# A change to a kernel

A Trainium2 kernel in raw Bass. Each change is traced through the code before it is run; then its result is given, and at the end why.

## The inputs

From the reference program:

~~~python
D_MODEL = 1024
BATCH = 1
SEQ = 512
DEPTH = 2
HEAD_DIM = 64
NSA_HEADS = 16
NSA_GROUPS = 2
NSA_HPG = NSA_HEADS // NSA_GROUPS
NSA_WIDTH = NSA_HEADS * HEAD_DIM
CMP_BLOCK = 32
CMP_STRIDE = 16
CMP_HIDDEN = 2 * HEAD_DIM
SEL_BLOCK = 64
SEL_TOPK = 8
WINDOW = 512
SEL_Q_BLOCK = 64
FOX_HEADS = 16
FOX_WIDTH = FOX_HEADS * HEAD_DIM
Q_BLOCK = 128
ROPE_THETA = 10000.0
RMS_EPS = 1e-6
NEG_INF = -1e30
FORCED_SCORE = 1e4
SPLITS = (
    NSA_WIDTH,
    3 * 2 * NSA_GROUPS * HEAD_DIM,
    3 * NSA_HEADS,
    NSA_WIDTH,
    FOX_WIDTH,
    FOX_WIDTH,
    FOX_WIDTH,
    FOX_HEADS,
    FOX_WIDTH,
    2 * D_MODEL,
)
IN_COLS = sum(SPLITS)
kernel_name = 'nsa_fox_gated_hybrid'
_drawn_inputs = setup_inputs
def setup_inputs(seed: int = 0) -> dict:
    key = jax.random.key(seed)
    ks = jax.random.split(key, 14)
    f32 = jnp.float32
    def nrm(k, shape, scale):
        return jax.random.normal(k, shape, f32) * scale
    return {
        'x': nrm(ks[0], (BATCH, SEQ, D_MODEL), 1.0),
        'norm_g': 1.0 + nrm(ks[1], (DEPTH, D_MODEL), 0.01),
        'w_in': nrm(ks[2], (DEPTH, D_MODEL, IN_COLS), D_MODEL ** -0.5),
        'b_forget': jax.random.uniform(ks[3], (DEPTH, FOX_HEADS), f32, 1.0, 5.0),
        'cmp_pe_k': nrm(ks[4], (DEPTH, CMP_BLOCK, HEAD_DIM), 0.1),
        'cmp_w1_k': nrm(ks[5], (DEPTH, CMP_BLOCK * HEAD_DIM, CMP_HIDDEN), (CMP_BLOCK * HEAD_DIM) ** -0.5),
        'cmp_w2_k': nrm(ks[6], (DEPTH, CMP_HIDDEN, HEAD_DIM), CMP_HIDDEN ** -0.5),
        'cmp_pe_v': nrm(ks[7], (DEPTH, CMP_BLOCK, HEAD_DIM), 0.1),
        'cmp_w1_v': nrm(ks[8], (DEPTH, CMP_BLOCK * HEAD_DIM, CMP_HIDDEN), (CMP_BLOCK * HEAD_DIM) ** -0.5),
        'cmp_w2_v': nrm(ks[9], (DEPTH, CMP_HIDDEN, HEAD_DIM), CMP_HIDDEN ** -0.5),
        'w_proj_nsa': nrm(ks[10], (DEPTH, NSA_WIDTH, D_MODEL), NSA_WIDTH ** -0.5),
        'w_proj_fox': nrm(ks[11], (DEPTH, FOX_WIDTH, D_MODEL), FOX_WIDTH ** -0.5),
        'w_out': nrm(ks[12], (DEPTH, D_MODEL, D_MODEL), D_MODEL ** -0.5),
        'final_g': 1.0 + nrm(ks[13], (D_MODEL,), 0.01),
    }
def setup_inputs(seed=0):
    import zlib
    import numpy as np
    out = dict(_drawn_inputs(seed))
    spreads = {}
    factors = {'norm_g': 8.0,
     'cmp_pe_k': 8.0,
     'cmp_w1_k': 2.826,
     'cmp_w2_k': 2.778,
     'cmp_pe_v': 4.951,
     'final_g': 5.485}
    for name, (base, spread) in spreads.items():
        noise = np.random.default_rng([zlib.crc32(name.encode()), seed]).standard_normal(out[name].shape)
        drawn = base * np.exp(spread * noise) if base else spread * noise
        out[name] = __import__('jax').numpy.asarray(drawn.astype(out[name].dtype))
    for name, factor in factors.items():
        out[name] = (out[name] * factor).astype(out[name].dtype)
    return out
~~~

## The kernel

This version passes the check below. Parts that the changes do not touch are left out, as marked.

~~~python
from contextlib import ExitStack
import numpy as np
import concourse.bass as bass
from concourse import mybir
F32 = mybir.dt.float32
F32R = mybir.dt.float32r
ALU = mybir.AluOpType
ACT = mybir.ActivationFunctionType
AX_X = mybir.AxisListType.X
P = 128
T = 512
D = 1024
# ... lines 13 to 36 left out
C_ZB = C_F + HEADS
C_RA = C_ZB + D
C_RB = C_RA + D
IN_COLS = C_RB + D
KV_UNITS = [(C_KV, P), (C_KV + P, P), (C_G, 3 * HEADS), (C_F, HEADS),
            (C_KV + 2 * P, P), (C_QA, P), (C_KV + 4 * P, P), (C_KV + 3 * P, P), (C_KV + 5 * P, P), (C_ZA, P)]
U_VALUES, U_CYCLE, U_MERGE, U_OUT, U_ALL = 9, 18, 56, 88, 96
V_CHUNKS = 4
CYCLE_UNITS = 5
# ... lines 46 to 57 stand in the diff
    level = 0.0
    while sum(max(0.0, level - b) for b in busy) < total:
        level += 0.05
    cum, done = [], 0.0
    for b in busy:
        done += max(0.0, level - b)
# ... lines 64 to 71 stand in the diff
    def __init__(self, last=False):
        self.last = last
# ... lines 74 to 81 stand in the diff
        for s, cost in ((1, 2.0), (5, 2.0), (10, 1.0), (18, 1.0)):
            busy[s] += cost
        if last:
            busy = [b + 0.8 if KEY_SLOT <= s < CYCLE_STEPS else b for s, b in enumerate(busy)]
        self.cum = spread(24 * CYCLE_UNITS, busy)
        self.begin, self.end = {}, []
        for u in range(CYCLE_UNITS):
            first = next(s for s in range(self.slots) if self.cum[s] > 24 * u)
            self.begin.setdefault(first, []).append(u)
            self.end.append(next(s for s in range(self.slots) if self.cum[s] >= 24 * u + 24))
    @staticmethod
    def score_cost(n):
# ... lines 94 to 97 left out
    def turn_cost(n):
        return (0.5, 1.0, 1.5, 2.0)[NSA_ORDER[n % 8][1] if n < 16 else n % QT]
    @staticmethod
    def value_cost(n):
        return 5.6 if (n % 8 in (4, 7) if n < 16 else n % QT == QT - 1) else 0.0
class Cycle:
    def __init__(self, l, i, g, first=False, last=False, next_g=None):
        self.l, self.i, self.g, self.first, self.last = l, i, g, first, last
        self.next_g = g if next_g is None else next_g
        self.plan = Plan(last)
        self.first_unit = l * U_ALL + U_CYCLE + CYCLE_UNITS * i
        self.nsa, self.fox = Pair(True, l, i, g), Pair(False, l, i, g)
    def unit(self, u):
        return divmod(self.first_unit + u, 2)
    def step(self, s):
        if s < 0:
            return None if self.first else (Pair(False, self.l, self.i - 1, self.g), 8 + s)
        if s < 16:
            return self.nsa, s
        if s < CYCLE_STEPS:
            return self.fox, s - 16
        return None if self.last else (Pair(True, self.l, self.i + 1, self.next_g), s - CYCLE_STEPS)
class Pair:
    def __init__(self, nsa, l, i, group):
        self.nsa, self.l, self.i, self.g = nsa, l, i, group
        self.steps = 16 if nsa else 8
        self.b = 0 if nsa else 1
        self.s0 = l * S_ALL + CYCLE_STEPS * i + (0 if nsa else 16)
# ... lines 126 to 128 left out
    def at(self, s):
        if not self.nsa:
            return divmod(s, QT)
        a, qt = NSA_ORDER[s % 8]
        return 2 * (s // 8) + a, qt
    def starts(self, s):
        return s % 8 in (0, 2) if self.nsa else s % QT == 0
    def ends(self, s):
        return s % 8 in (4, 7) if self.nsa else s % QT == QT - 1
# ... lines 138 to 148 left out
def bass_trunk(nc, x, norm_g, w_in, b_forget, pe_k, w1_k, w2_k, pe_v, w1_v, w2_v, w_nsa, w_fox,
               w_out, final_g, rope_c, rope_s, out):
    ctx = ExitStack()
    with ctx:
        scope = [ctx]
        def sb(name, shape, dt=F32):
            return scope[-1].enter_context(nc.sbuf_tensor(name, shape, dt))
# ... lines 156 to 158 left out
            return ctx.enter_context(nc.semaphore(name))
        kcb = sb("kcb", [P, GROUPS, 2 * N_PAD])
        gates = sb("gates", [P, QT, 3 * HEADS])
        gains = sb("gains", [P, GAINS + PLACES])
        norm_small = sb("norm_small", [P, 2 * QT])
        squared, rstd_t = norm_small[:, 0:QT], norm_small[:, QT:2 * QT]
        small = sb("small", [P, 8])
        b_f, past_first = small[:, 0:DEPTH], small[:, DEPTH:DEPTH + 1]
        early_mean = small[:, QT:2 * QT]
# ... lines 168 to 174 stand in the diff
        w_raw = sb("w_raw", [P, 2, KT, P])
        w_hi = sb("w_hi", [P, 2, KT, P], F32R)
        w_lo = sb("w_lo", [P, 2, KT, P], F32R)
        cosT = sb("cosT", [P, T])
        sinT = sb("sinT", [P, T])
        causal = sb("causal", [P, T])
        cmp_mask = sb("cmp_mask", [P, QT, 2, N_PAD])
        ident = sb("ident", [P, P])
        ones = sb("ones", [P, P])
        q_nsa = sb("q_nsa", [P, 2, T], F32R)
        q_fox = sb("q_fox", [P, 2, 2, T], F32R)
        v_raw = sb("v_raw", [P, T])
        vcb = sb("vcb", [P, GROUPS, 2, P], F32R)
        with ExitStack() as own_place:
            scope.append(own_place)
            y_all = [sb(f"y_all{n}", [P, PAIRS, T]) for n in range(2)]
            scope.pop()
        with ExitStack() as own_place:
            scope.append(own_place)
            v_all = sb("v_all", [P, 2, PAIRS, T], F32R)
            scope.pop()
        with ExitStack() as own_place:
            scope.append(own_place)
# ... lines 198 to 200 left out
        with ExitStack() as own_place:
            scope.append(own_place)
# ... lines 203 to 213 left out
        sb("place_of_y_and_m", [P, 2, KT, T])
        with ExitStack() as own_place:
            scope.append(own_place)
            xT = sb("xT", [P, KT, T])
            scope.pop()
        with ExitStack() as own:
            scope.append(own)
            v_pair = sb("v_pair", [P, 2, 2, QT, 2 * HD], F32R)
            o_low = sb("o_low", [HD, 2, T])
# ... lines 223 to 229 stand in the diff
            kk_lo = sb("kk_lo", [P, 2, 2, T], F32R)
            q_raw = sb("q_raw", [P, T])
            q_swap = sb("q_swap", [P, T])
            q_rope = sb("q_rope", [P, T])
            z_silu = sb("z_silu", [P, 2, T])
            z_th = sb("z_th", [P, T])
            qk_raw = sb("qk_raw", [P, T])
            pc = sb("pc", [P, 2 * QT, N_PAD])
            pc_t = sb("pc_t", [P, T], F32R)
# ... lines 239 to 242 left out
        with ExitStack() as own:
            scope.append(own)
# ... lines 245 to 255 left out
        with ExitStack() as own:
            scope.append(own)
# ... lines 258 to 261 left out
            yt_lo.append(sb("yt_lo1", [P, KT, T], F32R))
            m_sum = [sb("m_sum", [P, T]), v_raw]
            scope.pop()
        with ExitStack() as own:
            scope.append(own)
# ... lines 267 to 280 left out
        scores = [psum(f"scores{n}", [P, T]) for n in range(2)]
# ... lines 282 to 284 left out
        x_banks = turned + scores
        x_places = turned + scores + [o_pair, misc] + turned
# ... lines 287 to 356 left out
        s_max = sem("s_max")
# ... lines 358 to 403 left out
        wo_view = w_out.rearrange("l (k p) c -> p l k c", p=P)
        kv_widths = [w for _, w in KV_UNITS]
        N_CONSTS = 12
        F_ROWS, F_OWN = slice(GF // 2, GF), slice(3 * HEADS, GF)
        def apart(eng):
            eng.nop(nofuse=True)
        def key_cols(qt):
            return P * (qt + 1)
        def cycles(l, body):
# ... lines 413 to 418 stand in the diff
        def values_banks(half):
            return (turned[0], turned[1], scores[1], scores[0]) if half == 0 else (acc[0], misc, o_pair, turned[0])
        def values_parts(half, t):
            first = 2 * HD * t
            bank = values_banks(half)[t][:, :].rearrange("p (i h c) -> p h i c", i=V_CHUNKS, h=2)
            if half == 0:
                return [(bank, v_all[:, :, 1:1 + V_CHUNKS, first:first + 2 * HD])]
            return [(bank[:, :, 0:V_CHUNKS - 1], v_all[:, :, 1 + V_CHUNKS:PAIRS, first:first + 2 * HD]),
                    (bank[:, :, V_CHUNKS - 1], v_last[:, :, first:first + 2 * HD])]
# ... lines 428 to 431 left out
        def own(h):
            return slice(HD * h, HD * h + HD)
        def other(h):
            return own(1 - h)
        def every_other(rows, odd):
            return pc_t[rows, :].rearrange("p (j r c) -> p r j c", j=QT // 2, r=2)[:, odd]
        def turned_pc(odd):
            return misc[own(odd), 0:2 * P].rearrange("p (j c) -> p j c", j=QT // 2)
        def late_out(u):
            return slice(P * (u - KT // 2), P * (u - KT // 2) + P)
        def x_late(h):
            return o_nat[:, 2 * h:2 * h + 2, LATE:D], scores[h][:, :].rearrange("p (q c) -> p q c", q=2)
# ... lines 444 to 455 left out
        def turned_tiles(s, qt):
            bank = turned[s % 2][:, 0:P * (qt + 1)]
            return bank if qt == 0 else bank.rearrange("p (k c) -> p k c", k=qt + 1)
        block = ctx.enter_context(nc.Block())
        @block.sync
        def _(sp):
            def load(src, l, col, width, half, par, free=None):
                sp.wait_ge(w_lo_done, 2 * half + par + 1 if free is None else free)
                apart(sp)
                sp.dma_start(w_raw[:, par:par + 1, :, 0:width],
                             src[:, bass.ds(l, 1), :, bass.ds(col, width)]).then_inc(w_landed[par], 16)
# ... lines 467 to 486 left out
            for l in range(DEPTH):
# ... lines 488 to 493 left out
                for to, n in ((gf_raw[:, :, 0:3 * HEADS], 2), (gf_raw[:, :, 3 * HEADS:GF], 3)):
                    col, width = KV_UNITS[n]
                    sp.dma_start(to.unsqueeze(1), w_view[:, bass.ds(l, 1), :, bass.ds(col, width)]
# ... lines 497 to 540 left out
        def _(pool):
            pool.memset(ident[:, :], 0.0).then_inc(consts, 1)
            pool.memset(ones[:, :], 1.0).then_inc(consts, 1)
            pool.wait_ge(consts, 2)
            pool.affine_select(out=ident[:, :], in_=ident[:, :], compare_op=ALU.not_equal, fill=1.0,
# ... lines 546 to 596 left out
            def gate_output(pair):
                pool.wait_ge(o_read, 2 * pair.r + 3)
                apart(pool)
                pool.wait_ge(z_done, pair.r + 2)
                apart(pool)
                y = y_all[0 if pair.nsa else 1][:, bass.ds(pair.i, 1), :]
                pool.tensor_tensor(y, y, z_silu[:, pair.b:pair.b + 1, :], ALU.mult).then_inc(y_mul, 1)
# ... lines 604 to 608 left out
                pool.wait_ge(rope_parts, 2 * (c + 1))
                apart(pool)
                pool.tensor_tensor(q_rope[:, :], q_rope[:, :], q_swap[:, :], ALU.add).then_inc(rope_done, 1)
            def bias_of(pair):
                pool.wait_ge(s_mm, pair.s0 - 15)
                apart(pool)
                for h in range(2):
                    first = HD * (1 - h)
                    pool.dma_start(kf_lo[first:first + 2, h, :],
# ... lines 618 to 626 stand in the diff
                    ins = pool.tensor_scalar(p, p, row_inv[:, ring:ring + 1], None, ALU.mult)
                else:
                    gate = gates[:, qt, bass.ds(2 * pair.i + HEADS * branch + h, 1)]
                    ins = pool.tensor_scalar(p, p, row_inv[:, ring:ring + 1], gate, ALU.mult, ALU.mult)
                ins.then_inc(s_scaled, 1)
            def body(cycle):
                plan, l, i = cycle.plan, cycle.l, cycle.i
                todo = {}
                def at(slot, what):
                    todo.setdefault(slot, []).append(what)
                at(0, lambda: bias_of(cycle.fox))
                at(2, lambda: compressed_shift(cycle.nsa.m))
# ... lines 639 to 645 stand in the diff
                    at(plan.end[2] + 4, lambda: q_sin(l * 10 + 3 + i))
                    at(plan.end[2] + 5, lambda: q_sum(l * 10 + 3 + i))
                for s in range(max([plan.slots] + [k + 1 for k in todo])):
                    if s < plan.slots and s - LAG_SCALE < CYCLE_STEPS and cycle.step(s - LAG_SCALE):
                        scale_step(*cycle.step(s - LAG_SCALE))
                    for what in todo.get(s, []):
                        what()
            for l in range(DEPTH):
                if l == 0:
# ... lines 655 to 673 left out
                for h in range(2):
                    pool.memset(kf_lo[other(h), h, :].bitcast(F32), 0.0).then_inc(pads, 1)
# ... lines 676 to 688 left out
        def _(act):
            elsewhere = [0]
            def split_hi(half, par, width=P, wait=True):
# ... lines 692 to 694 left out
                act.activation(w_hi[:, par, :, 0:width], w_raw[:, par, :, 0:width],
# ... lines 696 to 719 left out
            def q_round(heads, waits, src=q_rope):
                for s, value in waits:
                    act.wait_ge(s, value)
                for h in heads:
                    ins = act.activation(q_nsa[own(h), h, :], src[own(h), :], ACT.Copy)
                if 1 in heads:
                    ins.then_inc(part_hi_done, 1)
            def qf_round(waits):
                for s, value in waits:
                    act.wait_ge(s, value)
                for h in range(2):
                    ins = act.activation(q_fox[own(h), h, :, :],
                                         qk_raw[own(h), :].unsqueeze(1).broadcast_to([HD, 2, T]), ACT.Copy)
                ins.then_inc(part_hi_done, 1)
            def kf_round(waits, heads=(0, 1)):
                for s, value in waits:
                    act.wait_ge(s, value)
# ... lines 737 to 743 stand in the diff
            def k_round(src, places, waits):
                for s, value in waits:
                    act.wait_ge(s, value)
                for h, (b, stream) in enumerate(places):
                    for rows in (own(h), other(h)):
                        ins = act.activation(kk_hi[rows, b, stream, :], src[own(h), :], ACT.Copy)
                ins.then_inc(part_hi_done, 1)
            def v_round(n, to):
                act.wait_ge(v_turned, n + 1)
# ... lines 753 to 762 left out
            def body(cycle):
                plan, l, i, nsa, fox = cycle.plan, cycle.l, cycle.i, cycle.nsa, cycle.fox
                todo = {}
                def at(slot, what):
                    todo.setdefault(slot, []).append(what)
                for slot, units in plan.begin.items():
# ... lines 769 to 771 left out
                at(plan.end[0] + 2, lambda: qf_round([(qk_raw_done, qk + 1), (s_mm, nsa.s0 + 1)]))
                key = plan.end[1] + (1 if cycle.first else 0)
# ... lines 774 to 776 left out
                if not cycle.last:
                    for lag, what in ((2, lambda: swap_copy(c, (0, 1))),
                                      (3, lambda: swap_copy(c, (2, 3))),
                                      (6, lambda: q_round((0,), [(rope_done, c + 1), (s_mm, fox.s0 + 1)])),
                                      (7, lambda: q_round((1,), []))):
                        at(plan.end[2] + lag, what)
                z = 2 if cycle.last else 3
                at(plan.end[z] + 4, lambda: z_tanh_of(fox.r, 1))
                if not cycle.first:
# ... lines 786 to 794 stand in the diff
                    a, qt = pair.at(s)
                    act.wait_ge(s_turned, pair.s0 + s + 1)
                    if pair.starts(s) and not (cycle.first and pair.nsa and a < 2):
                        act.wait_ge(pv_mm, pair.a0 + a - 1)
                    act.activation(pt_tiles(pt_hi, a, qt), turned_tiles(s, qt), ACT.Copy)\
                        .then_inc(pt_hi_done, 1)
                def lower_half(pair, h):
                    act.wait_ge(pv_mm, pair.a0 + pair.steps // QT // 2 * (h + 1))
                    act.activation(o_low[:, h, :], o_pair[HD:2 * HD, :], ACT.Copy, scale=0.5).then_inc(o_low_done, 1)
# ... lines 804 to 812 stand in the diff
                    at(plan.end[3] + 3, lambda: gate_tanh(l, 0, 0))
                if cycle.first:
                    at(2, lambda: z_tanh_of(2 * PAIRS * l, 0))
                m = nsa.m
                def cmp_exponent():
                    act.wait_ge(cmp_pool, 3 * m + 1)
                    act.activation(pc[:, :, :], pc[:, :, :], ACT.Exp, scale=SCALE).then_inc(cmp_exp, 1)
                def cmp_copy():
                    act.wait_ge(cmp_turned, m + 1)
                    for odd in range(2):
                        ins = act.activation(every_other(own(0), odd), turned_pc(odd), ACT.Copy)
                    ins.then_inc(cmp_pt_hi, 1)
                at(3, cmp_exponent)
                at(7, cmp_copy)
# ... lines 827 to 833 stand in the diff
                        what()
            act.dma_start(gain_rows[0:KT * DEPTH, :], norm_g.rearrange("l (k p) -> (l k) p", p=P)).then_inc(gains_landed, 16)
            act.dma_start(gain_rows[KT * DEPTH:GAINS, :], final_g.rearrange("(k p) -> k p", p=P)).then_inc(gains_landed, 16)
            for a, pe in ((0, pe_k), (1, pe_v)):
                first = P - PLACES + a * DEPTH * CJ
                act.dma_start(gain_rows[first:first + DEPTH * CJ, :], pe.rearrange("l (j a) d -> (l j) (a d)", a=2)
                              ).then_inc(places_landed, 16)
            act.wait_ge(consts, 2)
            table_of_sqrt()
# ... lines 843 to 877 left out
            for l in range(DEPTH):
# ... lines 879 to 881 left out
                def compression_source(a):
                    act.wait_ge(c_raw_done, 2 * l + a + 1)
                    for g in range(GROUPS):
                        for par in range(2):
                            src = c_raw[own(g), a, :].rearrange("d (m a) -> d a m", a=2)
                            ins = act.activation(c_src[own(par), a, g, :], src[:, par, :], ACT.Copy)
# ... lines 888 to 908 left out
                act.activation(f_b[F_ROWS, :], f_b[F_ROWS, :], ACT.Exp, scale=-1.0).then_inc(f_exp, 1)
# ... lines 910 to 1055 left out
        def _(dve):
            def split_lo(half, par, width=P):
                dve.wait_ge(w_hi_done, 2 * half + par + 1)
                dve.tensor_tensor(w_lo[:, par, :, 0:width], w_raw[:, par, :, 0:width],
                                  w_hi[:, par, :, 0:width], ALU.subtract).then_inc(w_lo_done, 1)
# ... lines 1061 to 1084 left out
            def diagonals(n):
                for qt in range(QT):
                    ins = dve.tensor_scalar(rstd_diag[:, qt, :], ident[:, :], rstd_t[:, qt:qt + 1], None, ALU.mult)
# ... lines 1088 to 1090 left out
            def raw_of(half, par, c, waits, to=q_raw, bank=None):
# ... lines 1092 to 1094 left out
                scaled(to[:, :], acc[par][:, :] if bank is None else bank).then_inc(raw_done, 1)
# ... lines 1096 to 1110 left out
            def q_rest(parts, src=q_rope):
                dve.wait_ge(part_hi_done, parts + 1)
                for h in range(2):
                    ins = dve.tensor_tensor(q_nsa[other(h), h, :], src[own(h), :], q_nsa[own(h), h, :],
                                            ALU.subtract)
                ins.then_inc(part_lo_done, 1)
            def qf_rest(parts):
                dve.wait_ge(part_hi_done, parts + 1)
                for h in range(2):
                    ins = dve.tensor_tensor(q_fox[other(h), h, 0, :], qk_raw[own(h), :], q_fox[own(h), h, 0, :],
                                            ALU.subtract)
                ins.then_inc(part_lo_done, 1)
            def kf_rest(parts, heads=(0, 1), m=None):
# ... lines 1124 to 1127 left out
                for h in heads:
                    ins = dve.tensor_tensor(kf_lo[own(h), h, :], qk_raw[own(h), :], kf_hi[own(h), h, :],
# ... lines 1130 to 1134 left out
            def k_rest(src, places, parts):
                dve.wait_ge(part_hi_done, parts + 1)
                for h, (b, stream) in enumerate(places):
                    for rows in (own(h), other(h)):
                        ins = dve.tensor_tensor(kk_lo[rows, b, stream, :], src[own(h), :],
                                                kk_hi[own(h), b, stream, :], ALU.subtract)
# ... lines 1141 to 1149 left out
            def body(cycle):
                plan, l, i, nsa, fox = cycle.plan, cycle.l, cycle.i, cycle.nsa, cycle.fox
                todo = {}
                def at(slot, what):
                    todo.setdefault(slot, []).append(what)
                parts = l * 26 + 3 + 3 * i
                qk = 2 * (l * PAIRS + i)
                z = 2 if cycle.last else 3
                for slot, units in plan.begin.items():
# ... lines 1159 to 1166 left out
                at(plan.end[0] + 1, lambda: qk_of(0))
                at(plan.end[0] + 3, lambda: qf_rest(parts))
                key = plan.end[1] + (1 if cycle.first else 0)
# ... lines 1170 to 1172 left out
                if not cycle.last:
                    c = l * 10 + 3 + i
                    at(plan.end[2] + 1, lambda: raw_of(*cycle.unit(2), c, [(rope_done, c), (cmp_s, nsa.m + 1)]))
                    at(plan.end[2] + 4, lambda: q_cos(l * 10 + 3 + i))
                    at(plan.end[2] + 8, lambda: q_rest(parts + 2))
                at(plan.end[z] + 2, lambda: z_raw_of(*cycle.unit(z), fox.r, 1))
                at(plan.end[z] + 5, lambda: z_silu_of(fox.r, 1))
                if not cycle.first:
                    late = max(0, Plan().end[4] + 1 - CYCLE_STEPS)
                    at(late, lambda: z_raw_of(*cycle.unit(-1), nsa.r, 0))
                    at(late + 3, lambda: z_silu_of(nsa.r, 0))
# ... lines 1184 to 1202 stand in the diff
                    dve.wait_ge(pt_hi_done, pair.s0 + s + 1)
                    dve.tensor_tensor(pt_tiles(pt_lo, a, qt), turned_tiles(s, qt), pt_tiles(pt_hi, a, qt),
                                      ALU.subtract).then_inc(pt_lo_done, 1)
                def head_output(pair, h):
                    dve.wait_ge(o_low_done, 2 * pair.r + h + 1)
                    y = y_all[0 if pair.nsa else 1][own(h), bass.ds(pair.i, 1), :]
                    dve.scalar_tensor_tensor(y, o_pair[0:HD, :].unsqueeze(1), 0.5, o_low[:, h:h + 1, :],
                                             ALU.mult, ALU.add).then_inc(o_read, 1)
# ... lines 1211 to 1219 stand in the diff
                m = nsa.m
                def cmp_top():
                    dve.wait_ge(cmp_s, m + 1)
                    flat = misc[:, 0:2 * QT * N_PAD].rearrange("p (a n) -> p a n", n=N_PAD)
                    mask = cmp_mask[:, :, :, :].rearrange("p q h n -> p (q h) n")
                    dve.tensor_tensor(pc[:, :, :], flat, mask, ALU.add).then_inc(cmp_dve, 1)
                    dve.wait_ge(cmp_dve, 4 * m + 1)
                    dve.tensor_reduce(pc_max[:, :], pc[:, :, :], AX_X, ALU.max).then_inc(cmp_dve, 1)
                def cmp_norm():
# ... lines 1229 to 1232 left out
                def cmp_rest():
                    dve.wait_ge(cmp_pt_hi, m + 1)
                    for odd in range(2):
                        ins = dve.tensor_tensor(every_other(own(1), odd), turned_pc(odd), every_other(own(0), odd),
# ... lines 1237 to 1239 left out
                at(4, cmp_norm)
                at(8, cmp_rest)
                if cycle.first:
                    at(3, lambda: z_silu_of(2 * PAIRS * l, 0))
                for s in range(max([plan.slots] + [k + 1 for k in todo])):
                    def step(lag):
                        now = s < plan.slots and s - lag < CYCLE_STEPS
                        return cycle.step(s - lag) if now else None
                    if step(LAG_SCALE):
# ... lines 1249 to 1255 stand in the diff
                        what()
            dve.memset(row_inv[:, 0:1], 0.0).then_inc(w_lo_done, 2)
            dve.memset(row_inv[:, 1:2], 0.0).then_inc(z_done, 1)
            dve.memset(row_sum[:, 1:2], 0.0).then_inc(z_raw_done, 1)
            dve.memset(row_inv[:, 2:3], 0.0).then_inc(y_mul, 2)
            dve.memset(row_inv[:, 3:4], 0.0).then_inc(m_part, 2)
            dve.memset(row_sum[:, 0:1], 0.0).then_inc(o_read, 1)
            def turned_x(k):
                dve.wait_ge(x_turned, k + 1)
# ... lines 1265 to 1291 left out
            for l in range(DEPTH):
# ... lines 1293 to 1338 left out
                raw_of(*kv(4), l * 10, [(rope_done, l * 10)] if l else [], bank=scores[0][:, :])
# ... lines 1340 to 1375 left out
                ck = scores[0][0:HD, 0:GROUPS * N_PAD].rearrange("d (g n) -> d g n", g=GROUPS)
                for h in range(2):
                    dve.tensor_scalar(kcb[own(h), :, N_PAD * h:N_PAD * h + N_PAD], ck, 0.5, None,
# ... lines 1379 to 1541 left out
        def _(pe):
# ... lines 1543 to 1550 left out
            def unit_piece(first, last, half, par, width=P, hi=None, lo=None, each_k=None, free=None, bank=None,
                           late_lo=False, place=None):
                for n in range(first, last):
# ... lines 1554 to 1568 left out
                    own_w = w[:, par, k, 0:width] if place is None else (u_lo if which == 2 else u_hi)[:, k, place]
                    ins = pe.matmul((bank or acc[par])[0:width, :], own_w, rhs,
# ... lines 1571 to 1573 left out
            def bank_read(cycle, u):
# ... lines 1575 to 1582 left out
                return (z_raw_done, r + 3) if cycle.last else (raw_done, l * 10 + 4 + i)
            def turn_v(n, src):
                pe.wait_ge(v_raw_done, n + 1)
                for kt in range(QT):
                    ins = pe.transpose(misc[:, P * kt:P * kt + P], src[:, P * kt:P * kt + P], ident[:, :])
                ins.then_inc(v_turned, 1)
            def body(cycle):
                plan, l, i, nsa, fox = cycle.plan, cycle.l, cycle.i, cycle.nsa, cycle.fox
                extra = {}
                def score_step(pair, s, parts=(0, 1)):
# ... lines 1593 to 1595 left out
                    bank, first = pair.score_place(s)
                    if first:
                        return
                    both = pair.nsa and qt == 0
# ... lines 1600 to 1608 left out
                    if 0 in parts and not (cycle.first and pair is nsa and s < 2):
                        pe.wait_ge(s_max, pair.s0 + s - (2 if pair.nsa and s % 8 == 3 else 1))
                    if both:
                        to = scores[bank][:, 0:2 * P].rearrange("p (s c) -> p s c", s=2)
                        k_hi, k_lo = kk_hi[:, pair.g, :, 0:P], kk_lo[:, pair.g, :, 0:P]
                    else:
                        to = scores[bank][:, 0:n]
# ... lines 1616 to 1620 left out
                    if 1 in parts:
                        pe.matmul(to, q_with, k_lo, start=False, stop=True).then_inc(s_mm, 2 if both else 1)
                def turn_step(pair, s, scored=None, ended=None):
                    qt = pair.at(s)[1]
                    if scored:
                        score_step(*scored, parts=(0,))
                    if ended:
                        value_narrow(*ended, 0)
                    pe.wait_ge(s_scaled, pair.s0 + s + 1)
                    if cycle.first and pair is nsa and s == 0:
                        pe.wait_ge(vf_lo_done, 2 * QT * (l + 1))
                    if not (cycle.first and pair is nsa and s < 2):
# ... lines 1633 to 1639 stand in the diff
                            score_step(*scored, parts=(1,))
                        if kt == 0 and ended:
                            value_narrow(*ended, 1)
                def value_step(pair, a):
                    h, stream, _ = pair.atts()[a]
                    per_head = pair.steps // QT // 2
                    first, last = a % per_head == 0, a % per_head == per_head - 1
                    pe.wait_ge(pt_lo_done, pair.s0 + pair.steps_to(a))
                    if first:
                        pe.wait_ge(o_read, 2 * pair.r + h + 1)
                    if cycle.first and pair is nsa and a == 0:
                        pe.wait_ge(cb_ready, CB_PARTS * (l + 1))
                    if a == 0 and pair.nsa:
                        pe.wait_ge(v_lo_done, 2 * l + 2)
                    for kt in range(QT - 1):
                        q0 = P * kt
                        v = v_pair[:, pair.g, stream, kt, :] if pair.nsa else fox_values(pair.i, stream, kt)
                        for m, pt in enumerate((pt_hi, pt_lo)):
                            pe.matmul(o_pair[:, q0:T], v, pt[:, a % 2, 384 * kt + q0:384 * kt + T],
                                      start=first and (kt, m) == (0, 0), stop=False)
                def value_narrow(pair, a, m):
                    h, stream, _ = pair.atts()[a]
                    per_head, kt = pair.steps // QT // 2, QT - 1
                    v = v_pair[:, pair.g, stream, kt, :] if pair.nsa else fox_values(pair.i, stream, kt)
                    ins = pe.matmul(o_pair[:, P * kt:T], v, (pt_hi, pt_lo)[m][:, a % 2, 384 * kt + P * kt:384 * kt + T],
# ... lines 1665 to 1677 left out
                def cmp_turn():
                    pe.wait_ge(cmp_pool, 3 * nsa.m + 3)
                    apart(pe)
                    for j in range(QT // 2):
                        ins = pe.transpose(misc[:, P * j:P * j + P],
                                           pc[:, 4 * j:4 * j + 4, :].rearrange("p h n -> p (h n)"), ident[:, :])
                    ins.then_inc(cmp_turned, 1)
                def cmp_values(h):
                    if h == 0:
                        pe.wait_ge(cmp_pt_lo, nsa.m + 1)
                    pe.matmul(o_pair[:, :], vcb[:, nsa.g, h, :], pc_t[:, :], start=False, stop=False)
# ... lines 1689 to 1712 stand in the diff
                    if not turns and s < plan.slots and ended_at(s):
                        value_narrow(*ended_at(s), 0)
                        value_narrow(*ended_at(s), 1)
                    if scored and not narrow:
                        score_step(*scored)
                    want = plan.cum[s] if s < plan.slots else done
                    while done < want:
                        u = done // 24
                        stop = min(want, 24 * u + 24)
                        unit_piece(done - 24 * u, stop - 24 * u, *cycle.unit(u), free=bank_read(cycle, u))
                        done = stop
                    for what in extra.get(s, []):
                        what()
                if cycle.last:
# ... lines 1727 to 1740 left out
            def turn_x(k):
                pe.wait_ge(x_landed[k // 2], 16)
                for i in range(QT):
                    ins = pe.transpose(x_places[k][:, P * i:P * i + P], x_nat[:, i, P * k:P * k + P], ident[:, :])
# ... lines 1745 to 1748 left out
            pe.transpose(misc[:, 0:GAINS], gain_rows[0:GAINS, :], ident[0:GAINS, 0:GAINS]).then_inc(gains_turned, 1)
# ... lines 1750 to 1771 left out
            for l in range(DEPTH):
# ... lines 1773 to 1789 left out
                if l == 0:
                    pe.wait_ge(x_odd, 2)
                    pe.wait_ge(places_landed, 32)
                    pe.transpose(misc[:, GAINS:GAINS + PLACES], gain_rows[P - PLACES:P, :],
                                 ident[P - PLACES:P, P - PLACES:P]).then_inc(places_turned, 1)
# ... lines 1795 to 1802 left out
                kv(4, bank=scores[0])
# ... lines 1804 to 1809 left out
                if l:
                    for qt in range(QT):
                        pe.transpose(misc[:, 2 * P + 32 * qt:2 * P + 32 * qt + 32], rstd[0:32, P * qt:P * qt + P],
                                     ident[0:32, 0:32])
                for i in range(QT):
                    ins = pe.transpose(misc[:, 48 * i:48 * i + 48], g_th[:, P * i:P * i + P],
                                       ident[0:3 * HEADS, 0:3 * HEADS])
# ... lines 1817 to 1823 left out
                pe.matmul(scores[0][0:HD, 0:64], c_w2[:, 0, :], c_hid[:, 0, :], start=True,
# ... lines 1825 to 1835 left out
                def values(n):
# ... lines 1837 to 1841 left out
                    for t in range(QT):
                        bank, cols = values_banks(part)[t], slice(P * t, P * t + P)
# ... lines 1844 to 1851 left out
                        for j in range(2):
                            for m, (u, w) in enumerate(((u_hi, 0), (u_lo, 0), (u_hi, 1))):
                                ins = pe.matmul(bank[:, :], u[:, 2 * c + j, cols], w_of[w][:, j, :],
# ... lines 1855 to 1885 left out
                def turn_out(k):
# ... lines 1887 to 1889 left out
                    for i in range(QT):
                        ins = pe.transpose(turned[k % 2][:, P * i:P * i + P], o_t[:, k % 2, P * i:P * i + P], ident[:, :])
                    ins.then_inc(o_turned, 1)
                def turn_x_late():
                    pe.wait_ge(x_back, 16 * DEPTH)
                    for qt in range(QT):
                        for p in range(2):
                            first = 2 * P * (qt % 2) + P * p
                            ins = pe.transpose(scores[qt // 2][:, first:first + P],
                                               xT[:, KT - 2 + p, P * qt:P * qt + P], ident[:, :])
# ... lines 1900 to 1909 left out
            def last_piece(qt, first=0, last=24):
                cols = slice(P * qt, P * qt + P)
                for n in range(first, last):
# ... lines 1913 to 1945 left out
def kernel(**inputs):
# ... lines 1947 to 1950 left out
    for name in _INS:
        a = np.ascontiguousarray(inputs[name])
        arrays[f"in_{name}_dram"] = a
        args.append(nc.dram_tensor(f"in_{name}_dram", a.shape, mybir.dt.from_np(a.dtype), kind="ExternalInput").ap())
    for name, a in zip(("rope_cos", "rope_sin"), rope_tables()):
        arrays[f"in_{name}_dram"] = a
        args.append(nc.dram_tensor(f"in_{name}_dram", a.shape, mybir.dt.from_np(a.dtype), kind="ExternalInput").ap())
    args.append(nc.dram_tensor("out_0_dram", (1, T, D), F32, kind="ExternalOutput").ap())
# ... lines 1959 to 1961 left out
~~~

## The check

Each version is built for the chip and then run in the instruction-level simulator with its race detector on. The run must end, and the outputs must be finite and agree with the reference within bounds. A version can fail by a data race, a semaphore race, a deadlock, NaN or inf, wrong values, a read of memory that it has not written, or a refusal by the build. The simulator fills memory that was never written with NaN and refuses most reads of bytes that still belong to an earlier tile.

## Change 1, to the kernel above

~~~diff
--- before.py
+++ after.py
@@ -46,12 +46,11 @@
 CYCLE_STEPS = 24
 S_ALL = CYCLE_STEPS * PAIRS
 A_ALL = 6 * PAIRS
-SM_RING = 4
+SM_RING = 5
 CB_PARTS = 10
 C_PLACE = 2 * CJ * P + 2 * HD + GROUPS * T + 2 * CJ * GROUPS * N_PAD + 4 * GROUPS * N_PAD
 GAINS, PLACES = (DEPTH + 1) * KT, 2 * DEPTH * CJ
-LAG_SCALE, LAG_TURN, LAG_PT, LAG_PV = 1, 2, 3, 4
-LAG_NARROW = LAG_PV + 2
+LAG_SCALE, LAG_PV = 1, 5
 KEY_SLOT = 12
 PT_COLS = 3 * 384 + T
 def spread(total, busy):
@@ -64,8 +63,12 @@
         cum.append(min(total, int(done)))
     cum[-1] = total
     return cum
-def both(s, lag):
-    return (lag + 1, lag) if (s - lag) % 2 else ()
+def turn_lags(s):
+    return (4, 3) if s % 2 else ()
+def low_lags(s):
+    return () if s % 2 else (5, 4)
+def narrow_lags(s):
+    return (7, 6) if s % 2 else ()
 NSA_ORDER = [(0, 1), (0, 0), (1, 0), (0, 2), (0, 3), (1, 1), (1, 2), (1, 3)]
 SCORE_COST = {(0, 0): 1.0, (1, 0): 0.0}
 class Plan:
@@ -74,8 +77,8 @@
         self.slots = CYCLE_STEPS + (LAG_PV if last else 0)
         busy = [0.0] * self.slots
         for s in range(self.slots):
-            for lags, cost in (((-1,), self.score_cost), (both(s, LAG_TURN), self.turn_cost),
-                               (both(s, LAG_PV), self.value_cost)):
+            for lags, cost in (((-1,), self.score_cost), (turn_lags(s), self.turn_cost),
+                               ((LAG_PV,), self.value_cost)):
                 for lag in lags:
                     if not last or s - lag < CYCLE_STEPS:
                         busy[s] += cost((s - lag) % CYCLE_STEPS)
@@ -168,7 +171,7 @@
         row_max = sb("row_max", [P, SM_RING])
         row_sum = sb("row_sum", [P, SM_RING])
         row_inv = sb("row_inv", [P, SM_RING])
-        sb("up_to_2_kb", [P, 32])
+        sb("up_to_2_kb", [P, 29])
         u_hi = sb("u_hi", [P, KT, T], F32R)
         u_lo = sb("u_lo", [P, KT, T], F32R)
         rstd = sb("rstd", [P, T])
@@ -223,7 +226,7 @@
             v_last = sb("v_last", [P, 2, T], F32R)
             pt_hi = sb("pt_hi", [P, 2, PT_COLS], F32R)
             pt_lo = sb("pt_lo", [P, 2, PT_COLS], F32R)
-            prob = sb("prob", [P, SM_RING, T])
+            prob = sb("prob", [P, SM_RING - 1, T])
             kf_hi = sb("kf_hi", [P, 2, T], F32R)
             kf_lo = sb("kf_lo", [P, 2, T], F32R)
             kk_hi = sb("kk_hi", [P, 2, 2, T], F32R)
@@ -413,6 +416,8 @@
             for i in range(PAIRS):
                 body(Cycle(l, i, i // (PAIRS // GROUPS), first=i == 0, last=i == PAIRS - 1,
                            next_g=min(i + 1, PAIRS - 1) // (PAIRS // GROUPS)))
+        def prob_of(ring):
+            return v_raw if ring == SM_RING - 1 else prob[:, ring, :]
         def fox_values(i, stream, kt):
             cols = slice(2 * HD * kt, 2 * HD * kt + 2 * HD)
             return v_last[:, stream, cols] if i == PAIRS - 1 else v_all[:, stream, i + 1, cols]
@@ -618,9 +623,9 @@
                                    f_dram[bass.ds(2 * pair.i + h, 1)].rearrange("h a t -> (h a) t")
                                    ).then_inc(f_landed, 16)
             def scale_step(pair, s):
-                (a, qt), ring = pair.at(s), s % SM_RING
+                (a, qt), ring = pair.at(s), (pair.s0 + s) % SM_RING
                 h, _, branch = pair.atts()[a]
-                p = prob[:, ring, 0:P * (qt + 1)]
+                p = prob_of(ring)[:, 0:P * (qt + 1)]
                 pool.wait_ge(s_inv, pair.s0 + s + 1)
                 apart(pool)
                 if branch is None:
@@ -639,7 +644,7 @@
                 at(4, lambda: compressed_scale(cycle.nsa.m, i))
                 if not cycle.first:
                     at(10, lambda: gate_output(Pair(False, l, i - 1, cycle.g)))
-                at(CYCLE_STEPS + 1 if cycle.last else 16 + LAG_PV + 3, lambda: gate_output(cycle.nsa))
+                at(CYCLE_STEPS + 1 if cycle.last else 23, lambda: gate_output(cycle.nsa))
                 if cycle.last:
                     at(CYCLE_STEPS + LAG_PV, lambda: gate_output(cycle.fox))
                 else:
@@ -737,7 +742,7 @@
                 for h in heads:
                     for rows in (own(h), other(h)):
                         ins = act.activation(kf_hi[rows, h, :], qk_raw[own(h), :], ACT.Copy)
-                        if h == 0 and rows == own(0):
+                        if h == 0 and rows == other(0):
                             ins.then_inc(kf_first, 1)
                 if 1 in heads:
                     ins.then_inc(part_hi_done, 1)
@@ -786,9 +791,9 @@
                     at(max(0, Plan().end[4] + 1 - CYCLE_STEPS) + 2, lambda: z_tanh_of(nsa.r, 0))
                 def exp_step(pair, s):
                     t = pair.s0 + s
-                    ring, width = s % SM_RING, P * (pair.at(s)[1] + 1)
+                    ring, width = t % SM_RING, P * (pair.at(s)[1] + 1)
                     act.wait_ge(s_max, t + 1)
-                    act.activation(prob[:, ring, 0:width], prob[:, ring, 0:width], ACT.Exp,
+                    act.activation(prob_of(ring)[:, 0:width], prob_of(ring)[:, 0:width], ACT.Exp,
                                    bias=row_max[:, ring:ring + 1], scale=-1.0,
                                    accum_out=row_sum[:, ring:ring + 1]).then_inc(s_exp, 1)
                 def hi_step(pair, s):
@@ -804,9 +809,9 @@
                 if not cycle.first:
                     before = Pair(False, l, i - 1, cycle.g)
                     at(1, lambda: lower_half(before, 0))
-                    at(LAG_PV + 1, lambda: lower_half(before, 1))
-                at(8 + LAG_PV + 1, lambda: lower_half(nsa, 0))
-                at(16 + LAG_PV + 1, lambda: lower_half(nsa, 1))
+                    at(5, lambda: lower_half(before, 1))
+                at(13, lambda: lower_half(nsa, 0))
+                at(21, lambda: lower_half(nsa, 1))
                 if cycle.last:
                     at(CYCLE_STEPS + 1, lambda: lower_half(fox, 0))
                     at(CYCLE_STEPS + LAG_PV, lambda: lower_half(fox, 1))
@@ -827,7 +832,7 @@
                 for s in range(max([plan.slots] + [k + 1 for k in todo])):
                     if s < CYCLE_STEPS:
                         exp_step(*cycle.step(s))
-                    for lag in both(s, LAG_TURN):
+                    for lag in turn_lags(s):
                         if s < plan.slots and s - lag < CYCLE_STEPS and cycle.step(s - lag):
                             hi_step(*cycle.step(s - lag))
                     for what in todo.get(s, []):
@@ -1184,19 +1189,19 @@
                 if cycle.last:
                     at(plan.end[3] + 1, lambda: gate_of(*cycle.unit(3)[:1], l, 0, 0))
                 def max_step(pair, s):
-                    t, qt, ring = pair.s0 + s, pair.at(s)[1], s % SM_RING
+                    t, qt, ring = pair.s0 + s, pair.at(s)[1], (pair.s0 + s) % SM_RING
                     width = P * (qt + 1)
                     bank, first = pair.score_place(s)
                     dve.wait_ge(s_mm, t + 1)
                     if not (cycle.first and pair.nsa and s < SM_RING):
                         dve.wait_ge(s_turned, t - SM_RING + 1)
                     apart(dve)
-                    dve.tensor_tensor_reduce(prob[:, ring, 0:width], scores[bank][:, first:first + width],
+                    dve.tensor_tensor_reduce(prob_of(ring)[:, 0:width], scores[bank][:, first:first + width],
                                              causal[:, T - width:T], -SCALE, BIG, ALU.add, ALU.min,
                                              row_max[:, ring:ring + 1]).then_inc(s_max, 1)
                 def invert_step(pair, s):
                     dve.wait_ge(s_exp, pair.s0 + s + 1)
-                    ring = s % SM_RING
+                    ring = (pair.s0 + s) % SM_RING
                     dve.reciprocal(row_inv[:, ring:ring + 1], row_sum[:, ring:ring + 1]).then_inc(s_inv, 1)
                 def lo_step(pair, s):
                     a, qt = pair.at(s)
@@ -1211,9 +1216,9 @@
                 if not cycle.first:
                     before = Pair(False, l, i - 1, cycle.g)
                     at(2, lambda: head_output(before, 0))
-                    at(LAG_PV + 2, lambda: head_output(before, 1))
-                at(8 + LAG_PV + 4, lambda: head_output(nsa, 0))
-                at(16 + LAG_PV + 2, lambda: head_output(nsa, 1))
+                    at(6, lambda: head_output(before, 1))
+                at(16, lambda: head_output(nsa, 0))
+                at(22, lambda: head_output(nsa, 1))
                 if cycle.last:
                     at(CYCLE_STEPS + 2, lambda: head_output(fox, 0))
                     at(CYCLE_STEPS + LAG_PV, lambda: head_output(fox, 1))
@@ -1249,7 +1254,7 @@
                         invert_step(*step(LAG_SCALE))
                     if step(0):
                         max_step(*step(0))
-                    for lag in both(s, LAG_PT):
+                    for lag in low_lags(s):
                         if step(lag):
                             lo_step(*step(lag))
                     for what in todo.get(s, []):
@@ -1633,7 +1638,7 @@
                         pe.wait_ge(pt_lo_done, pair.s0 + s - 1)
                     for kt in range(qt + 1):
                         ins = pe.transpose(turned[s % 2][:, P * kt:P * kt + P],
-                                           prob[:, s % SM_RING, P * kt:P * kt + P], ident[:, :])
+                                           prob_of((pair.s0 + s) % SM_RING)[:, P * kt:P * kt + P], ident[:, :])
                         if kt == qt:
                             ins.then_inc(s_turned, 1)
                         if kt == 0 and scored:
@@ -1689,24 +1694,24 @@
                 for slot, what in ((1, cmp_scores), (5, cmp_turn), (10, lambda: cmp_values(0)),
                                    (18, lambda: cmp_values(1))):
                     extra.setdefault(slot, []).insert(0, what)
-                def ending(s, lag):
-                    for n in (s - each for each in both(s, lag)):
-                        now = cycle.step(n) if n < CYCLE_STEPS else None
+                def ending(s, lags):
+                    for lag in lags:
+                        now = cycle.step(s - lag) if s - lag < CYCLE_STEPS else None
                         if now and now[0].ends(now[1]):
                             return now[0], now[0].at(now[1])[0]
                     return None
                 for s in range(plan.slots):
-                    if ending(s, LAG_PV):
-                        extra.setdefault(s, []).append(lambda now=ending(s, LAG_PV): value_step(*now))
+                    if ending(s, (LAG_PV,)):
+                        extra.setdefault(s, []).append(lambda now=ending(s, (LAG_PV,)): value_step(*now))
                 def ended_at(s):
-                    return ending(s, LAG_NARROW)
+                    return ending(s, narrow_lags(s))
                 if cycle.first:
                     score_step(nsa, 0)
                 done = 0
                 for s in range(max([plan.slots] + [k + 1 for k in extra])):
                     scored = cycle.step(s + 1) if s < CYCLE_STEPS else None
                     narrow = scored and not scored[0].nsa and scored[0].starts(scored[1])
-                    turns = [cycle.step(s - lag) for lag in both(s, LAG_TURN) if s < plan.slots and s - lag < CYCLE_STEPS]
+                    turns = [cycle.step(s - lag) for lag in turn_lags(s) if s < plan.slots and s - lag < CYCLE_STEPS]
                     turns = [step for step in turns if step]
                     for n, step in enumerate(turns):
                         turn_step(*step, scored=scored if narrow and n == 0 else None, ended=ended_at(s) if n == 0 else None)
~~~

### Trace

1. Hunks in diff order.
- `SM_RING` 4→5; `LAG_PV` 4→5; `LAG_TURN`, `LAG_PT`, `LAG_NARROW` dropped.
- `both` becomes `turn_lags` (odd slots, 4 and 3), `low_lags` (even, 5 and 4) and `narrow_lags` (odd, 7 and 6).
- `Plan` takes the new turn and value slots.
- Pad 32→29 floats; `prob` keeps four places.
- `prob_of` gives `v_raw` for ring 4.
- Pool's scale, ACT's exp, DVE's max and invert, and PE's transpose use ring `(s0+s) % 5`.
- `gate_output(nsa)` is written 23.
- `kf_first` increments after rows `other(0)`.
- Slots of `lower_half` and `head_output` become literals.
- `ending` takes lags; `value_step` sits at lag 5.

2. Space and shapes. The three row tensors grow from 12 to 15 floats and the pad shrinks by 3: 44 before, 44 after. `prob` is `SM_RING - 1` = 4 places, as before, so every later address stands. `v_raw` is [P, T] F32, equal to one `prob` place, and it sits outside the reused scopes. Each operand keeps its memory and dtype. This closes.

3. Is the ring index the same everywhere? Pool, ACT, DVE (max, invert) and PE all use the global count modulo 5. `S_ALL` is 192, so layer 1 begins at ring 2. Had one site kept `s % SM_RING`, step 16 (fox s=0) would split; none of the printed sites does. Row slot 4 of `row_max`, `row_sum` and `row_inv` is written by max, exp and invert before it is read.

4. Reuse of a place. `dve.wait_ge(s_turned, t - SM_RING + 1)` at t=5 waits for 1, step 0's transpose, which is ring 0's earlier user. At t=24 it waits for 20, so step 19. At t=191 it waits for 187, so step 186. The skip for `s < SM_RING` covers five first uses per layer. In layer 1 those are t=192..196, rings 2, 3, 4, 0, 1. Their layer 0 readers lie behind DVE's last `lo_step`, which waited `pt_hi_done` and through it `s_turned`. Row scalars follow the same chain, since a transpose waits on `s_scaled`.

5. Who else uses `v_raw`? It is `m_sum[1]` in the merge. The first prob write there is t=4 in layer 0 and t=194 (s=2) in layer 1. That max waits `s_mm` of its own score, issued at PE slot 3 or 1. The Trainium skill's TensorE page says MATMULs start and complete in program order, and a transpose is a MATMUL, so the later score's increment covers PE's earlier reads.

6. Does `m_sum[1]` get written while ring 4 is live? Its last uses are t=189 (step 21 of the last cycle) and t=379 (step 19). Step 21 is turned at slot 25. Merge sums need both `y_all` halves, which end with the fox output after slot 28. The last cycle contains only `gate_of` and `gate_tanh` of the merge in print; their bodies and the `m_sum` writers are left out. The printed lines show no overlap.

7. Turn coverage. Odd slot s turns s-4 and s-3: slot 3 gives -1 and 0, slot 5 gives 1 and 2, slot 23 gives 19 and 20. The next cycle's slot 1 gives 21 and 22, its slot 3 gives 23 and 24. In the first cycle negatives return `None` and are filtered. In the last, slots=29, slot 27 gives 23 and drops 24. Low halves: slot 6 gives 1 and 2, slot 28 gives 23. Every step appears once and in rising order, as the counters need.

8. Deadlock through `turned` banks? Turn n waits `pt_lo_done >= s0+s-1`, step n-2's low half. At slot 19, turns 15 and 16 need low halves 13 and 14; DVE issues both at slot 18, after `max_step(18)`. Max 18 needs turn 13, PE slot 17. Highs 13 and 14 are at ACT slot 17. At slot 5, turn 2 needs low half 0, DVE slot 4. Max 20 needs turn 15, in PE slot 19, along with score 20 itself. No cycle.

9. Value slots. Ending steps 4, 7, 12, 15, 19, 23 give 9, 12, 17, 20, 24 (next 0) and 28 (next 4). Their last low halves are at DVE slots 8, 12, 16, 20, 24, 28. At slot 12 PE waits for low half 7, behind max 12; score 12 was issued at PE slot 11. Slot 0 needs low half 19 behind max 24, whose score was at slot 23. Both resolve.

10. Narrow parts fall at 11, 13, 19, 21, 25, 29, each after its value step. `hi_step` at a buffer's start waits `pv_mm` of attention a-2. Step 8 at ACT slot 11 needs the narrow of step 4, emitted in turn 7 of PE slot 11. Step 20 at slot 23 needs slot 21. Step 2 of the next cycle at slot 5 needs the narrow inside turn 1 of that slot, before turn 2. For the last cycle slot 29 lies past `plan.slots`, as before (28 then); the closing lines are left out.

11. `o_pair` hand-over. `lower_half(nsa, 0)` at 13 matches narrow 13; `head_output` at 16; the next head's value at 17 waits `o_read`. For head 1: 21, 22, then value at 24. Fox: 1, 2, then 4; 5, 6, then 9. Last cycle: 25, 26, 28, and 29 for the end. `cmp_values` at 10 and 18 follows the starting matmuls at 9 and 17. Each `start=True` is behind the DVE read of the bank.

12. `kf_first`. `rows` runs `own(0)` then `other(0)`; the condition is met exactly once, one ACT instruction later. The count is unchanged and a waiter now has both halves of head 0 behind it. ACT needs nothing between the two, so no new wait cycle.

13. Does the shifted `Plan` push the fox key too late? Value work is now 0, 4, 9 rather than 3, 9 before slot 10, so `end[1]` can slip about a slot. `max_step(16)` needs score 16, which needs the key halves of head 0; a `kf_rest` of head 0 placed after it on DVE would hang. `score_cost` and the key slots are left out, so the exact number cannot be formed. `gate_output(nsa)` at 23 equals the old 16+4+3, and `head_output` at 22 precedes it.

14. Weighing. No printed line gives a race or stale read. What remains is the hidden key slot (a hang) and the hidden `m_sum` writers (a race). The riskiest new access is DVE's max into `v_raw`; `dve.wait_ge(s_mm, t + 1)` closes its entry and the `s_turned` wait its reuse. The forecast is that the version passes.

Verdict before the run: it passes the check (chance of passing: 77 in 100).

### Result

The version passed the check. It also gave the right result on a Trainium2 chip.

## Why change 1 passed

A near version failed with a data race:

~~~text
RaceCondition: Single-core race (core 0)
READ(kf_hi) without proper synchronization with prior op WRITE(kf_hi) which is Activation instruction #130, but this READ is only synchronized with Activation instructions through #129.
Prior Instruction I-2592 : ACT Activation out=[dt.float32r@kf_hi_set+65536:[[1024, 64], [1, 512]]] in=[dt.float32@qk_raw_set:[[512, 64], [1, 512]], 0, 1, 0] func=ActivationFunctionType.Copy 
[cut]
~~~

From that version to this one:

~~~diff
--- before.py
+++ after.py
@@ -743,5 +743,5 @@
                     for rows in (own(h), other(h)):
                         ins = act.activation(kf_hi[rows, h, :], qk_raw[own(h), :], ACT.Copy)
-                        if h == 0 and rows == own(0):
+                        if h == 0 and rows == other(0):
                             ins.then_inc(kf_first, 1)
                 if 1 in heads:
@@ -1698,5 +1698,5 @@
                     for lag in lags:
                         now = cycle.step(s - lag) if s - lag < CYCLE_STEPS else None
-                        if now and now[0].ends(now[1]) and (len(lags) == 1 or (s - lag) % 2 == lag % 2 - 1 + (lag == 6) * 2):
+                        if now and now[0].ends(now[1]):
                             return now[0], now[0].at(now[1])[0]
                     return None
~~~

Where it could most easily have broken is the fox key. In `kf_round`, head 0 is written by two activations: rows `own(0)`, then rows `other(0)`. `kf_first` is the early signal for head 0. The passing version raises it on `rows == other(0)`, so a waiter has both writes behind it.

The near version raised it on `own(0)`. Its message names a write at offset 65536 with row step 1024, which is row 64, 64 rows, from `qk_raw` row 0: the `other(0)` write. The read was ordered only through Activation #129, likely the `own(0)` write. The reader is likely PE's score; its `kf_first_lo` wait is left out. The near version's second difference is inert: for odd s, lag 7 gives 0 == 0 and lag 6 gives 1 == 1.

The kernel before the change also signalled on `own(0)`. Likely its schedule protected it: later waits, such as those through `s_exp` and `s_max`, covered the second write before the score. The new lags and `Plan` costs can move the key work. The key slots are left out, so this is not shown. The deciding rule comes from the message: a wait orders a read only behind the writes its increment covers.

The trace in hindsight. The forecast was right. Step 12 came nearest: it says a `kf_first` waiter "now has both halves of head 0 behind it", which is the fact that matters. It did not ask whether the old increment, after the `own(0)` write alone, would race under the new schedule.

One detail is false: step 5 puts the score of s=2 in layer 1 at PE slot 1. Steps 1 and 2 are the two `qt == 0` steps of one matmul pair (`then_inc(s_mm, 2 if both else 1)`), so that score is issued with step 1's, at slot 0. The step's conclusion is unchanged.

Step 13 rested on the left-out `score_cost` and key slots, and step 6 on the left-out `m_sum` writers. The result settles both doubts for the simulator: no hang and no race. The reported chip run also gave the right result. Step 13 asked only about a hang there, while the near version's run shows the fox key's exposed side was a race.

To carry over. When a change shifts the slots of a pipelined schedule, check that each early semaphore is raised on the last write its reader needs; an increment after the first of two writes may have been covered only by other waits.
